# A change to a kernel

A Trainium2 kernel in raw Bass for eight cores. Each change is traced through the code before it is run; then its result is given, and at the end why.

## The inputs

From the reference program:

~~~python
D_MODEL = 1024
BATCH = 8
SEQ = 2048
DEPTH = 1
DEC_BATCH = 128
DEC_SEQ = 8
PAST_LEN = 16384
D_MIX = D_MODEL
D_LRU = D_MIX // 2
D_POOL = D_MIX - D_LRU
N_LRU_HEADS = 8
LRU_HEAD_DIM = D_LRU // N_LRU_HEADS
LRU_CONV = 4
LRU_C = 8.0
POOL_WINDOWS = (2, 4, 8, 16)
N_POOL_GROUPS = len(POOL_WINDOWS)
POOL_GROUP_DIM = D_POOL // N_POOL_GROUPS
POOL_BUF = max(POOL_WINDOWS) - 1
D_IN = 2 * D_LRU + D_POOL
D_FF = 3 * D_MODEL
FFN_CONV = 3
EPS = 1e-6
def setup_inputs(seed: int = 0) -> dict:
    key = jax.random.key(seed)
    ks = jax.random.split(key, 24)
    f32 = jnp.float32
    nrm = lambda k, shape, sc: jax.random.normal(k, shape, f32) * sc
    a0 = jax.random.uniform(ks[13], (DEPTH, D_LRU), f32, minval=0.9, maxval=0.999)
    return {
        "x_prompt": nrm(ks[0], (BATCH, SEQ, D_MODEL), 1.0),
        "x_sample": nrm(ks[1], (DEC_BATCH, DEC_SEQ, D_MODEL), 1.0),
        "state_lru_conv": nrm(ks[2], (DEPTH, DEC_BATCH, LRU_CONV - 1, D_LRU), 1.0),
        "state_lru_h": nrm(ks[3], (DEPTH, DEC_BATCH, D_LRU), 0.5),
        "state_pool": nrm(ks[4], (DEPTH, DEC_BATCH, POOL_BUF, D_POOL), 1.0),
        "state_ffn_conv": nrm(ks[5], (DEPTH, DEC_BATCH, FFN_CONV - 1, 2 * D_FF), 1.0),
        "norm1_g": 1.0 + nrm(ks[6], (DEPTH, D_MODEL), 0.05),
        "w_in": nrm(ks[7], (DEPTH, D_MODEL, D_IN), D_MODEL ** -0.5),
        "lru_conv_w": nrm(ks[8], (DEPTH, LRU_CONV, D_LRU), LRU_CONV ** -0.5),
        "lru_conv_b": nrm(ks[9], (DEPTH, D_LRU), 0.01),
        "lru_wa": nrm(ks[10], (DEPTH, N_LRU_HEADS, LRU_HEAD_DIM, LRU_HEAD_DIM), LRU_HEAD_DIM ** -0.5),
        "lru_ba": nrm(ks[11], (DEPTH, D_LRU), 0.01),
        "lru_wx": nrm(ks[12], (DEPTH, N_LRU_HEADS, LRU_HEAD_DIM, LRU_HEAD_DIM), LRU_HEAD_DIM ** -0.5),
        "lru_bx": nrm(ks[14], (DEPTH, D_LRU), 0.01),
        "lru_lambda": jnp.log(a0) - jnp.log1p(-a0),
        "pool_w": nrm(ks[15], (DEPTH, N_POOL_GROUPS, POOL_GROUP_DIM, POOL_GROUP_DIM), POOL_GROUP_DIM ** -0.5),
        "pool_scale": 0.5 + nrm(ks[16], (DEPTH, D_POOL), 0.05),
        "w_out": nrm(ks[17], (DEPTH, D_MIX, D_MODEL), D_MIX ** -0.5),
        "norm2_g": 1.0 + nrm(ks[18], (DEPTH, D_MODEL), 0.05),
        "ffn_up": nrm(ks[19], (DEPTH, D_MODEL, 2 * D_FF), D_MODEL ** -0.5),
        "ffn_conv_w": nrm(ks[20], (DEPTH, FFN_CONV, 2 * D_FF), FFN_CONV ** -0.5),
        "ffn_conv_b": nrm(ks[21], (DEPTH, 2 * D_FF), 0.01),
        "ffn_down": nrm(ks[22], (DEPTH, D_FF, D_MODEL), D_FF ** -0.5),
        "final_g": 1.0 + nrm(ks[23], (D_MODEL,), 0.05),
    }
~~~

## The kernel

This version passes the check below. Parts that the changes do not touch are left out, as marked.

~~~python
from contextlib import ExitStack
import numpy as np
import concourse.bass as bass
import concourse.mybir as mybir
from concourse.bass_utils import run_bass_kernel_spmd
F32 = mybir.dt.float32
BF16 = mybir.dt.bfloat16
AF = mybir.ActivationFunctionType
ALU = mybir.AluOpType
NCORES = 8
D = 1024
SEQ = 2048
NS = 16
# ... lines 14 to 16 left out
POOL_W = (2, 4, 8, 16)
# ... lines 18 to 25 left out
HCOLS = C_REST + SEQ - P0
SEG_P = (384, 448, 448, 448, 320)
NSEG = len(SEG_P)
N1_OF = ((0, 1, 2, 3), (4, 5, 6, 7), (8, 9, 10), (11, 12, 13, 14), (15, 16))
O_OF = ((0, 1, 2, 3), (4, 5, 6), (7, 8, 9, 10), (11, 12, 13), (14, 15, 16))
# ... lines 31 to 40 left out
ARENA_WORDS = 39840
# ... lines 42 to 56 left out
    def wait_ge(self, sem, value):
        if value > self.passed.get(sem.name, 0):
            self.e.wait_ge(sem, value)
            self.passed[sem.name] = value
SEM_NAMES = (
    "in_vecs", "in_ident", "in_g1", "in_g2", "in_gf", "in_stlc", "in_sth", "in_stpool", "in_stffn", "in_wa", "in_wx", "in_pw",
    "in_win0", "in_win1", "in_win2", "in_win3", "in_wout", "in_xa0", "in_xa1", "in_xa2", "in_xa3", "in_xb0", "in_xb1", "in_xb2",
    "in_up0", "in_up1", "in_wda", "in_wdb", "in_wdc0", "in_wdc1", "in_wdc2", "in_wdc3", "in_wdc4", "in_r0", "in_r1", "in_r2",
    "out_x0", "out_x1", "out_x2", "out_y0", "out_y1", "out_state", "out_ffn",
    "pe_n1", "pe_win", "pe_gate", "pe_pool", "pe_wout", "pe_n2", "pe_up", "pe_down",
    "a_lam", "a_n1sq", "a_h1T", "a_cid", "a_olc", "a_zp", "a_gz", "a_pout", "a_tanh", "a_exp", "a_sqrt", "a_n2sq", "a_h2T",
    "a_uid", "a_ge", "a_ysq",
    "v_zero", "v_der", "v_pw", "v_n1xn", "v_zxs", "v_tap", "v_stap", "v_fixs", "v_fix", "v_xcb", "v_f1", "v_f", "v_fs", "v_scan",
# ... lines 70 to 72 left out
def build_program():
# ... lines 74 to 93 left out
    sth_d = din("sth", [128, 4 * NS])
# ... lines 95 to 109 left out
    UP_NO = {step: u for u, step in enumerate(UP_ORDER)}
# ... lines 111 to 130 left out
    def number_n1(j):
        use_bank(("n1", j), "a_h1T", j + 1)
    def number_n2(j):
        use_bank(("n2", j), "a_h2T", j + 1)
# ... lines 135 to 142 left out
    def number_zp(k, cs):
        for c in cs:
            use_bank(("win", k, 4 + c), "a_zp", 4 * k + c + 1)
    def number_zg(k):
        for c in range(4):
            use_bank(("win", k, 8 + c), "a_gz", 4 * k + c + 1)
    def number_gates(k):
        for c in range(4):
            use_bank(("gate", k, c, "x"), "a_tanh", 8 * k + 2 * c + 1)
            use_bank(("gate", k, c, "a"), "a_tanh", 8 * k + 2 * c + 2)
    def number_pool(k):
        for c in range(4):
            use_bank(("pool", k, c), "a_pout", 4 * k + c + 1)
    def number_up(pr, si):
        u = up_no(pr, si)
        if si == 0:
            if len(freed_by) % 2:
                freed_by.append(None)
            use_bank(("up", u, 0), "v_ut", ut(pr, si, 7))
            use_bank(("up", u, 1), "v_ut", ut(pr, si, 10))
        else:
            use_two(("up", u, 0), "v_ut", ut(pr, si, 2))
            use_two(("up", u, 1), "v_ut", ut(pr, si, 4))
    for j in N1_OF[0]:
        number_n1(j)
    for k in range(NSEG):
        n1 = N1_OF[k + 1] if k + 1 < NSEG else ()
        o = O_OF[k - 1] if k > 0 else ()
        left = left_of(k)
# ... lines 172 to 196 stand in the diff
            for j in n1[3:]:
                number_n1(j)
        for j in o[1:3]:
            number_wout(j)
        for j in o[:1]:
            number_n2(j)
        if len(o) == 4:
            number_wout(o[3])
            number_n2(o[1])
    left, o = left_of(NSEG), O_OF[NSEG - 1]
    number_up(0, 1)
    number_n2(left[0])
    number_up(1, 1)
    number_n2(left[1])
    number_wout(o[0])
    number_wout(o[1])
    number_up(0, 0)
    number_n2(o[0])
    number_wout(o[2])
    number_n2(o[1])
    number_up(1, 0)
    number_n2(o[2])
# ... lines 219 to 223 left out
    with es:
# ... lines 225 to 245 left out
            def bf16(self, *shape):
                n = int(np.prod(shape))
                nw = (n + 1) // 2
                a = arena[:, self.off:self.off + nw].bitcast(BF16)[:, 0:n]
                self.off += nw
                assert self.off <= self.end, self.off
                return self.shaped(a, shape)
# ... lines 253 to 256 left out
                if len(shape) == 2:
                    return a.rearrange("p (a b) -> p a b", a=shape[0])
                if len(shape) == 3:
                    return a.rearrange("p (a b c) -> p a b c", a=shape[0], b=shape[1])
                return a.rearrange("p (a b c d) -> p a b c d", a=shape[0], b=shape[1], c=shape[2])
        cm = Carver(0, ARENA_WORDS)
        w_in_bf = cm.bf16(8, 1536)
        acc = [cm.f32(512) for _ in range(4)]
        tr = [cm.f32(512) for _ in range(4)]
        ti = [cm.f32(512) for _ in range(4)]
        a2 = [cm.f32(512) for _ in range(4)]
        gz = [cm.f32(512) for _ in range(4)]
        xcb = [cm.bf16(512) for _ in range(4)]
        zpe = [cm.bf16(4, 15 + 449) for _ in range(2)]
        zxs = cm.f32(4, NS, 3 + LS)
        zps = cm.bf16(4, NS, 15 + LS)
        wa_bd = cm.bf16(4, 128)
        wx_bd = cm.bf16(4, 128)
        pwb = cm.bf16(4, 128)
        pws = cm.bf16(4, 128)
        pwn = cm.bf16(4, 128)
        dvec = cm.f32(4, 16)
        ones16 = cm.f32(16)
        fixS = cm.f32(16)
        fixSd = cm.bf16(16)
        sth = cm.f32(4, NS)
        fs = cm.f32(NS)
        g2r = cm.f32(D)
        mixP_at = cm.off
        mixP = cm.bf16(4, HCOLS)
        w_out_bf = cm.bf16(8, D)
        xb = [cm.f32(D) for _ in range(3)]
        xn2 = [cm.bf16(D) for _ in range(2)]
        opool = cm.f32(4, 17, 15)
        olc = cm.f32(4, 17, 3)
        oh = cm.f32(4, 17)
        top_at = cm.off
        g1r = cm.f32(D)
        xn1 = [cm.bf16(D) for _ in range(2)]
        cs = Carver(mixP_at, mixP_at + 4 * HCOLS // 2)
        stpool = cs.f32(4, NS, 15)
        stlc = cs.f32(4, NS, 3)
        cf = Carver(0, ARENA_WORDS)
        acc_u = [cf.f32(2, LMAX) for _ in range(NACC)]
        offn = cf.f32(48, 17, 2)
        actT = cf.bf16(24, NTOK)
        wda = cf.bf16(WD_A, D)
        assert top_at + 48 * NS <= cf.off
        hc = cf.f32(48, NS, 2)
# ... lines 306 to 344 left out
        with nc.Block() as block:
            @block.sync
            def _(e):
                q = Eng(e)
                def load_xa(j):
                    if j >= 4:
                        q.wait_ge(s["v_n1xn"], j - 3)
                    e.dma_start(out=xa[:, j % 4, :], in_=x_rows(j)).then_inc(s["in_xa%d" % (j % 4)], 16)
                def load_xb(j):
                    if j >= 3:
                        q.wait_ge(s["out_x%d" % (j % 3)], 16 * (j // 3))
                        q.wait_ge(s["v_n2xn"], j - 2)
                    e.dma_start(out=xb[j % 3], in_=x_rows(j)).then_inc(s["in_xb%d" % (j % 3)], 16)
                def spill_x1(j):
                    q.wait_ge(s["v_x1"], j + 1)
                    e.dma_start(out=x1_d[128 * j:128 * j + 128, :], in_=xb[j % 3]).then_inc(s["out_x%d" % (j % 3)], 16)
                load_xa(0)
                e.dma_start(out=vecs[:, :], in_=vecs_d[:, :]).then_inc(s["in_vecs"], 16)
                load_xa(1)
                e.dma_start(out=g1r, in_=g1r_d[:, :]).then_inc(s["in_g1"], 16)
# ... lines 365 to 374 stand in the diff
                    load_xb(j)
                for k in range(NSEG + 1):
                    if k + 2 < NSEG:
                        for j in N1_OF[k + 2]:
                            load_xa(j)
                    if k == NSEG - 1:
                        q.wait_ge(s["v_n1xn"], NTILES)
                        q.wait_ge(s["pe_n1"], NTILES)
                        e.dma_start(out=hc.rearrange("p a b c -> p (a b c)"), in_=stffn_d[:, :]).then_inc(s["in_stffn"], 16)
                    if k > 0:
                        for j in O_OF[k - 1]:
                            spill_x1(j)
                            if j + 3 < NTILES:
                                load_xb(j + 3)
                q.wait_ge(s["p_olc"], 4)
                q.wait_ge(s["a_olc"], 4)
                e.dma_start(out=olc_d[:, :], in_=olc.rearrange("p a b c -> p (a b c)")).then_inc(s["out_state"], 16)
                q.wait_ge(s["v_oh"], 4 * NSEG)
                e.dma_start(out=oh_d[:, :], in_=oh.rearrange("p a b -> p (a b)")).then_inc(s["out_state"], 16)
                q.wait_ge(s["p_set"], 4)
# ... lines 395 to 418 left out
            def _(e):
# ... lines 420 to 426 left out
                q.wait_ge(s["v_zero"], 2)
# ... lines 428 to 443 left out
                e.dma_start(out=pwb, in_=pw_d.rearrange("g i j -> i g j")).then_inc(s["in_pw"], 16)
# ... lines 445 to 458 left out
                def mix(k, c):
# ... lines 460 to 464 left out
                    e.tensor_tensor(out=H[:, c, col:col + L], in0=a2[c][:, 0:L], in1=gz[c][:, 0:L], op=ALU.mult).then_inc(s["p_mix"], 1)
# ... lines 466 to 469 left out
                def state_terms():
# ... lines 471 to 473 left out
                    e.tensor_tensor(out=hc_tmp, in0=hc[:, :, :, 1], in1=w1, op=ALU.mult).then_inc(s["p_hc"], 1)
                    e.tensor_tensor(out=hc[:, :, :, 0], in0=hc[:, :, :, 0], in1=w0, op=ALU.mult).then_inc(s["p_hc"], 1)
                    q.wait_ge(s["p_hc"], 2)
                    e.tensor_tensor(out=hc[:, :, :, 0], in0=hc[:, :, :, 0], in1=hc_tmp, op=ALU.add).then_inc(s["p_hc"], 1)
                    e.tensor_tensor(out=hc[:, :, :, 1], in0=hc[:, :, :, 1], in1=w0, op=ALU.mult).then_inc(s["p_hc"], 1)
                def gate_mult(pr, si):
# ... lines 480 to 482 left out
                    e.tensor_tensor(out=actT[:, pr, c0:c0 + L], in0=acc_u[u % NACC][:, 0, 0:L], in1=acc_u[u % NACC][:, 1, 0:L],
                                    op=ALU.mult).then_inc(s["p_gm"], 1)
                for k in range(NSEG):
                    n1 = N1_OF[k + 1] if k + 1 < NSEG else ()
# ... lines 487 to 492 left out
                    if k > 0:
                        Lp = SEG_P[k - 1]
                        q.wait_ge(s["a_zp"], 4 * k)
                        if k > 1:
                            q.wait_ge(s["pe_pool"], 4 * (k - 1))
# ... lines 498 to 505 left out
                    for j in (n1 if k == 0 else n1[2:]):
                        rstd1(j)
                    for c in range(4):
# ... lines 509 to 512 left out
                        e.tensor_tensor(out=a2[c][:, 0:L], in0=tr[c][:, 0:L], in1=tr[c][:, 0:L], op=ALU.mult).then_inc(s["p_a2"], 1)
# ... lines 514 to 560 left out
            def _(e):
# ... lines 562 to 587 left out
                def n1_turn(j):
                    q.wait_ge(s["in_ident"], 16)
                    bk = bank(("n1", j)).bitcast(BF16)
                    q.wait_ge(s["v_n1xn"], j + 1)
                    for kc in range(8):
                        ins = e.transpose(out=bk[:, kc * 128:(kc + 1) * 128], in_=xn1[j % 2][:, kc * 128:(kc + 1) * 128], identity=ident[:, :])
                    ins.then_inc(s["pe_n1"], 1)
# ... lines 595 to 600 left out
                def w_in_mm(k, i):
                    h = seg_hist(k) if i < 4 else 0
                    m = (i, 8 + i - 4, 4 + i - 8)[i // 4]
                    L, col = seg_len(k), seg_col(k)
                    bk = bank(("win", k, i))
                    q.wait_ge(s["in_win%d" % (3 if i in (2, 3) else i // 4)], 16)
                    q.wait_ge(s["a_h1T"], N1_OF[k][-1] + 1)
                    if h:
                        q.wait_ge(s["p_gap"], 1)
                    for kc in range(8):
                        ins = e.matmul(bk[:, 0:L + h], lhsT=w_in_bf[:, kc, m * 128:(m + 1) * 128], rhs=H[:, kc, col - h:col + L],
                                       start=(kc == 0), stop=(kc == 7))
                    ins.then_inc(s["pe_win"], 1)
                def gates_mm(k):
                    q.wait_ge(s["in_wa"], 32)
                    q.wait_ge(s["in_wx"], 32)
                    for c in range(4):
                        for x, w in (("x", wx_bd), ("a", wa_bd)):
                            bk = bank(("gate", k, c, x))
                            q.wait_ge(s["v_xcb"], 4 * k + c + 1)
                            e.matmul(bk[:, 0:seg_len(k)], lhsT=w[:, c, :], rhs=xcb[c][:, 0:seg_len(k)], start=True, stop=True).then_inc(s["pe_gate"], 1)
                def pool_mm(k, c):
                    w, Lp = POOL_W[c], SEG_P[k]
                    bk = bank(("pool", k, c))
                    q.wait_ge(s["v_pw"], 8)
                    q.wait_ge(s["a_zp"], 4 * k + c + 1)
                    q.wait_ge(s["p_set"], 4)
                    if k > 0:
                        q.wait_ge(s["p_zh"], k)
                    src = zpe[k % 2][:, c, :]
                    for t in range(w):
                        e.matmul(bk[:, 0:Lp], lhsT=pws[:, c, :], rhs=src[:, 15 - t:15 - t + Lp], start=(t == 0), stop=False)
                    ins = e.matmul(bk[:, 0:Lp], lhsT=pwn[:, c, :], rhs=src[:, 15:15 + Lp], start=False, stop=(k > 0))
                    if k == 0:
                        q.wait_ge(s["v_fix"], c + 1)
                        e.matmul(bk[:, 0:16], lhsT=pwb[:, c, :], rhs=fixSd, start=False, stop=True)
                        out3 = as3(bk[:, Lp:Lp + NSAMP])
                        for t in range(w):
                            e.matmul(out3, lhsT=pws[:, c, :], rhs=zps[:, c, :, 15 - t:15 - t + LS], start=(t == 0), stop=False)
                        ins = e.matmul(out3, lhsT=pwn[:, c, :], rhs=zps[:, c, :, 15:15 + LS], start=False, stop=True)
                    ins.then_inc(s["pe_pool"], 1)
                def w_out_mm(k, j):
                    bk = two(("wout", j))
                    col = tile_col(j)
                    q.wait_ge(s["in_wout"], 16)
                    q.wait_ge(s["a_pout"], 4 * k + 4)
                    q.wait_ge(s["p_mix"], 4 * k + 4)
                    for half in range(2):
                        for kc in range(8):
                            at = H[:, kc, col:col + 128] if kc < 4 else mixP[:, kc - 4, col:col + 128]
                            ins = e.matmul(bk[:, half * 512:half * 512 + 512], lhsT=at, rhs=w_out_bf[:, kc, half * 512:half * 512 + 512],
                                           start=(kc == 0), stop=(kc == 7))
                    ins.then_inc(s["pe_wout"], 1)
                def up_mm(pr, si):
                    u, st = up_no(pr, si), pr // 2
                    q.wait_ge(s["in_up%d" % (st % 2)], 32 * (st // 2 + 1))
                    q.wait_ge(s["a_h2T"], (S_TILE + 1, 11, NTILES)[si])
                    q.wait_ge(s["p_gap"], 2)
                    for gv in range(2):
                        wt = upb[st % 2][:, gv, :, (pr % 2) * 128:(pr % 2) * 128 + 128]
                        if si == 0:
                            bk = bank(("up", u, gv))
                            for kc in range(8):
                                ins = e.matmul(bk, lhsT=wt[:, kc, :], rhs=H[:, kc, 0:512], start=(kc == 0), stop=(kc == 7))
                        else:
                            bk = two(("up", u, gv))
                            c0, n0 = C_REST + UP_C[si] - 512 - 2, UP_N[0]
                            for kc in range(8):
                                for i in range(2):
                                    ins = e.matmul(bk[:, SLOT_AT + n0 * i:SLOT_AT + n0 * i + UP_N[i]], lhsT=wt[:, kc, :],
                                                   rhs=H[:, kc, c0 + n0 * i:c0 + n0 * i + UP_N[i]], start=(kc == 0), stop=(kc == 7))
                        ins.then_inc(s["pe_up"], 1)
                for j in N1_OF[0]:
                    n1_turn(j)
                for k in range(NSEG):
                    n1 = N1_OF[k + 1] if k + 1 < NSEG else ()
                    o = O_OF[k - 1] if k > 0 else ()
                    left = left_of(k)
                    for i in range(4):
# ... lines 680 to 708 stand in the diff
                        for j in n1[3:]:
                            n1_turn(j)
                    for j in o[1:3]:
                        w_out_mm(k - 1, j)
                    for j in o[:1]:
                        n2_turn(j)
                    if len(o) == 4:
                        w_out_mm(k - 1, o[3])
                        n2_turn(o[1])
                left, o = left_of(NSEG), O_OF[NSEG - 1]
                up_mm(0, 1)
                n2_turn(left[0])
                up_mm(1, 1)
                n2_turn(left[1])
                w_out_mm(NSEG - 1, o[0])
                w_out_mm(NSEG - 1, o[1])
                up_mm(0, 0)
                n2_turn(o[0])
                w_out_mm(NSEG - 1, o[2])
                n2_turn(o[1])
# ... lines 729 to 752 left out
            def _(e):
# ... lines 754 to 765 left out
                def n1_out(j):
                    q.wait_ge(s["pe_n1"], j + 1)
                    bk = bank_of(("n1", j)).bitcast(BF16).rearrange("p (k n) -> p k n", k=8)
                    act(H[:, :, tile_col(j):tile_col(j) + 128], bk, AF.Copy).then_inc(s["a_h1T"], 1)
# ... lines 770 to 783 left out
                        q.wait_ge(s["v_f1"], 4 * (k - 1) + c + 1)
                    if k == NSEG - 1:
                        act(olc[:, c, 0, :], bk[:, h + L - 3:h + L], AF.Copy).then_inc(s["a_olc"], 1)
                    act(acc[c][:, 0:L], bk[:, h:h + L], AF.Identity, scale=vcol(V_CW, 12 + c), bias=vcol(V_CB, c)).then_inc(s["a_cid"], 1)
                def zp_out(k, c):
                    Lp = SEG_P[k]
                    bk = bank_of(("win", k, 4 + c))
                    q.wait_ge(s["pe_win"], 12 * k + 4 + c + 1)
                    if k >= 2:
                        q.wait_ge(s["pe_pool"], 4 * (k - 2) + c + 1)
                        q.wait_ge(s["p_zh"], k - 1)
                    if k == 0:
                        q.wait_ge(s["p_set"], 4)
                        act(zps[:, c, :, 15:15 + LS], as3(bk[:, Lp:Lp + NSAMP]), AF.Copy)
                        act(opool[:, c, 1:17, 7:15], as3(bk[:, Lp:Lp + NSAMP]), AF.Copy)
                    if k == NSEG - 1:
                        act(opool[:, c, 0, :], bk[:, Lp - 15:Lp], AF.Copy)
                    act(zpe[k % 2][:, c, 15:15 + Lp], bk[:, 0:Lp], AF.Copy).then_inc(s["a_zp"], 1)
                def gz_out(k, c):
                    L = seg_len(k)
                    q.wait_ge(s["pe_win"], 12 * k + 8 + c + 1)
# ... lines 805 to 814 stand in the diff
                        act(ti[c][:, 0:L], bank_of(("gate", k, c, "x"))[:, 0:L], AF.Tanh, scale=0.5, bias=dcol(D_HBX, c)).then_inc(s["a_tanh"], 1)
                        q.wait_ge(s["pe_gate"], 8 * k + 2 * c + 2)
                        act(tr[c][:, 0:L], bank_of(("gate", k, c, "a"))[:, 0:L], AF.Tanh, scale=0.5, bias=dcol(D_HBA, c)).then_inc(s["a_tanh"], 1)
                def decay(k):
                    L = seg_len(k)
                    for c in range(4):
                        q.wait_ge(s["a_tanh"], 8 * k + 2 * c + 2)
                        act(tr[c][:, 0:L], tr[c][:, 0:L], AF.Exp, scale=dcol(D_HC, c), bias=dcol(D_HC, c)).then_inc(s["a_exp"], 1)
                def root(k):
                    L = seg_len(k)
                    for c in range(4):
                        q.wait_ge(s["p_a2"], 4 * k + c + 1)
                        act(a2[c][:, 0:L], a2[c][:, 0:L], AF.Sqrt, scale=-1.0, bias=1.0).then_inc(s["a_sqrt"], 1)
                def pool_out(k, c):
                    L, col = seg_len(k), seg_col(k)
                    q.wait_ge(s["pe_pool"], 4 * k + c + 1)
                    q.wait_ge(s["p_set"], 4)
                    act(mixP[:, c, col:col + L], bank_of(("pool", k, c))[:, 0:L], AF.Identity, scale=vcol(V_PS, c)).then_inc(s["a_pout"], 1)
                n1_sq(0)
                n1_sq(1)
                n1_out(0)
                n1_sq(2)
                n1_out(1)
                n1_sq(3)
                n1_out(2)
                n1_out(3)
                def up_id(pr, si, gv):
                    u, L, h, ch = up_no(pr, si), UP_L[si], UP_H[si], gv * 24 + pr
                    bk = up_bank(pr, si, gv)
                    q.wait_ge(s["pe_up"], 2 * u + gv + 1)
                    if u >= NACC:
                        q.wait_ge(s["p_gm"], u - NACC + 1)
                    ins = act(acc_u[u % NACC][:, gv, 0:L], bk[:, h:h + L], AF.Identity, scale=vcol(V_FCW, 96 + ch), bias=vcol(V_FCB, ch))
                    if si == 0:
                        ins = act(offn[:, ch, 1:17, :], as3(bk[:, P0:P0 + NSAMP])[:, :, LS - 2:LS], AF.Copy)
                    if si == 2:
                        ins = act(offn[:, ch, 0, :], bk[:, h + L - 2:h + L], AF.Copy)
                    ins.then_inc(s["a_uid"], 1)
                def up_gelu(pr, si):
                    u, L = up_no(pr, si), UP_L[si]
                    q.wait_ge(s["v_ut"], ut(pr, si, UT_G[si]))
                    act(acc_u[u % NACC][:, 0, 0:L], acc_u[u % NACC][:, 0, 0:L], AF.Gelu_apprx_tanh).then_inc(s["a_ge"], 1)
                for k in range(NSEG):
                    n1 = N1_OF[k + 1] if k + 1 < NSEG else ()
                    o = O_OF[k - 1] if k > 0 else ()
                    left = left_of(k)
                    for c in range(4):
# ... lines 862 to 874 stand in the diff
                        for j in n1[1:2]:
# ... lines 876 to 907 stand in the diff
                        n2_out(j)
                    for j in o[2:3]:
                        n2_sq(j)
                    if len(o) == 4:
                        n2_out(o[1])
                        n2_sq(o[3])
                    if k + 2 < NSEG:
                        for j in N1_OF[k + 2][:2]:
                            n1_sq(j)
                left, o = left_of(NSEG), O_OF[NSEG - 1]
                q.wait_ge(s["p_hc"], 4)
                up_id(0, 1, 0)
                n2_out(left[0])
                up_id(0, 1, 1)
                up_id(1, 1, 0)
                n2_out(left[1])
                up_gelu(0, 1)
                up_id(1, 1, 1)
                n2_sq(o[0])
                up_gelu(1, 1)
# ... lines 928 to 952 left out
            def _(e):
                q = Eng(e)
                e.memset(wa_bd, 0.0).then_inc(s["v_zero"], 1)
                e.memset(wx_bd, 0.0).then_inc(s["v_zero"], 1)
                q.wait_ge(s["in_vecs"], 16)
                e.tensor_scalar(out=der[:, 0:8], in0=vecs[:, V_BA:V_BA + 8], scalar1=0.5, scalar2=None, op0=ALU.mult).then_inc(s["v_der"], 1)
                q.wait_ge(s["a_lam"], 2)
                e.tensor_scalar(out=der[:, 8:12], in0=stats[:, 160:164], scalar1=-4.0, scalar2=None, op0=ALU.mult).then_inc(s["v_der"], 1)
                def n1_xn(j):
                    q.wait_ge(s["in_g1"], 16)
                    q.wait_ge(s["p_n1r"], 2 * j + 2)
                    e.scalar_tensor_tensor(out=xn1[j % 2], in0=xa[:, j % 4, :], scalar=stat(0, j, 2), in1=g1r, op0=ALU.mult,
                                           op1=ALU.mult).then_inc(s["v_n1xn"], 1)
# ... lines 966 to 969 left out
                def n2_xn(j):
                    q.wait_ge(s["in_g2"], 16)
                    q.wait_ge(s["p_n2r"], 2 * j + 2)
                    e.scalar_tensor_tensor(out=xn2[j % 2], in0=xb[j % 3], scalar=stat(1, j, 2), in1=g2r, op0=ALU.mult,
                                           op1=ALU.mult).then_inc(s["v_n2xn"], 1)
                def taps(k):
                    Lp, h = SEG_P[k], seg_hist(k)
                    for j in (2, 1, 0):
                        sh = 3 - j
                        for c in range(4):
# ... lines 980 to 984 left out
                            if h:
                                o_, i_ = acc[c][:, 0:Lp], bk[:, h - sh:h - sh + Lp]
                            else:
                                o_, i_ = acc[c][:, sh:Lp], bk[:, 0:Lp - sh]
                            e.scalar_tensor_tensor(out=o_, in0=i_, scalar=vcol(V_CW, j * 4 + c), in1=o_, op0=ALU.mult, op1=ALU.add).then_inc(s["v_tap"], 1)
                def sample_taps():
                    for j in (2, 1, 0):
                        for c in range(4):
                            q.wait_ge(s["v_zxs"], c + 1)
                            q.wait_ge(s["p_set"], 2)
                            if j < 2:
                                q.wait_ge(s["v_stap"], 4 * (1 - j) + c + 1)
                            o_ = as3(acc[c][:, P0:P0 + NSAMP])
                            e.scalar_tensor_tensor(out=o_, in0=zxs[:, c, :, j:j + LS], scalar=vcol(V_CW, j * 4 + c), in1=o_, op0=ALU.mult,
                                                   op1=ALU.add).then_inc(s["v_stap"], 1)
                def cast(k):
                    for c in range(4):
                        q.wait_ge(s["v_tap"], 12 * k + 8 + c + 1)
                        if k == 0:
                            q.wait_ge(s["v_stap"], 8 + c + 1)
# ... lines 1005 to 1013 stand in the diff
                def recurrence(k, c2):
                    L, Lp = seg_len(k), SEG_P[k]
                    for c in c2:
                        q.wait_ge(s["a_sqrt"], 4 * k + c + 1)
                        q.wait_ge(s["v_f1"], 4 * k + c + 1)
                        e.scalar_tensor_tensor(out=ti[c][:, 0:L], in0=ti[c][:, 0:L], scalar=0.5, in1=a2[c][:, 0:L], op0=ALU.mult,
                                               op1=ALU.mult).then_inc(s["v_f"], 1)
                    for c in c2:
                        q.wait_ge(s["v_f"], 4 * k + c + 1)
                        if k == 0:
                            first_a = as3(tr[c][:, P0:L])[:, :, 0]
                            first_f = as3(ti[c][:, P0:L])[:, :, 0]
                            q.wait_ge(s["in_sth"], 16)
                            if c > 0:
                                q.wait_ge(s["v_fs"], 3 * c)
                            e.tensor_tensor(out=fs, in0=first_a, in1=sth[:, c, :], op=ALU.mult).then_inc(s["v_fs"], 1)
                            q.wait_ge(s["v_fs"], 3 * c + 1)
                            e.tensor_tensor(out=first_f, in0=first_f, in1=fs, op=ALU.add).then_inc(s["v_fs"], 1)
                            e.memset(first_a, 0.0).then_inc(s["v_fs"], 1)
                            q.wait_ge(s["v_fs"], 3 * c + 3)
                        else:
                            q.wait_ge(s["v_oh"], 4 * (k - 1) + c + 1)
                        e.tensor_tensor_scan(out=a2[c][:, 0:L], data0=tr[c][:, 0:L], data1=ti[c][:, 0:L],
                                             initial=0.0 if k == 0 else oh[:, c, 0:1], op0=ALU.mult, op1=ALU.add).then_inc(s["v_scan"], 1)
                        q.wait_ge(s["v_scan"], 4 * k + c + 1)
                        if k == 0:
                            e.tensor_copy(out=oh[:, c, 1:17], in_=as3(a2[c][:, P0:L])[:, :, LS - 1])
                        e.tensor_copy(out=oh[:, c, 0:1], in_=a2[c][:, Lp - 1:Lp]).then_inc(s["v_oh"], 1)
                def pool_fix():
                    for c in range(4):
                        q.wait_ge(s["a_zp"], c + 1)
                        if c > 0:
                            q.wait_ge(s["v_fix"], c)
                            q.wait_ge(s["pe_pool"], c)
                        e.tensor_tensor_scan(out=fixS, data0=ones16, data1=zpe[0][:, c, 15:31], initial=0.0, op0=ALU.mult,
                                             op1=ALU.add).then_inc(s["v_fixs"], 1)
                        q.wait_ge(s["v_fixs"], c + 1)
                        e.tensor_tensor(out=fixSd, in0=fixS, in1=dvec[:, c, :], op=ALU.mult).then_inc(s["v_fix"], 1)
                n1_xn(0)
                n1_xn(1)
                e.memset(ones16, 1.0)
                for i, w in enumerate(POOL_W):
                    for t in range(w - 1):
                        e.memset(dvec[:, i, t:t + 1], 1.0 / (t + 1) - 1.0 / w)
                    ins = e.memset(dvec[:, i, w - 1:16], 0.0)
# ... lines 1059 to 1068 stand in the diff
                    if k == 0:
                        for c in range(4):
                            q.wait_ge(s["a_cid"], c + 1)
                            e.tensor_copy(out=zxs[:, c, :, 3:3 + LS], in_=as3(bank_of(("win", 0, c))[:, P0:P0 + NSAMP])).then_inc(s["v_zxs"], 1)
                    taps(k)
# ... lines 1074 to 1089 stand in the diff
                        n2_xn(j)
                    recurrence(k, (0, 1))
                    for j in o[2:3]:
                        x1_add(j)
                    for j in o[1:2]:
                        n2_xn(j)
                    recurrence(k, (2, 3))
                    for j in o[2:3]:
                        n2_xn(j)
                    if len(o) == 4:
                        x1_add(o[3])
                        n2_xn(o[3])
                    if k + 2 < NSEG:
                        for j in N1_OF[k + 2][:2]:
                            n1_xn(j)
                def tap(o_, i_, a, ch):
                    e.scalar_tensor_tensor(out=o_, in0=i_, scalar=vcol(V_FCW, a * 48 + ch), in1=o_, op0=ALU.mult, op1=ALU.add).then_inc(s["v_ut"], 1)
                def up_first(pr):
                    u = up_no(pr, 0)
                    n0 = ut(pr, 0, 0)
                    ac = acc_u[u % NACC]
# ... lines 1111 to 1152 left out
                for j in range(NTILES):
# ... lines 1154 to 1158 left out
                    e.scalar_tensor_tensor(out=yb[j % 2], in0=xr[j % 3], scalar=stat(2, j, 2), in1=gfr, op0=ALU.mult,
                                           op1=ALU.mult).then_inc(s["v_yst"], 1)
# ... lines 1161 to 1164 left out
def kernel(x_prompt, x_sample, state_lru_conv, state_lru_h, state_pool, state_ffn_conv,
# ... lines 1166 to 1191 left out
    for c in range(NCORES):
# ... lines 1193 to 1197 left out
        m["sth"] = np.ascontiguousarray(slh[s0:s1].reshape(NS, 4, 128).transpose(2, 1, 0)).reshape(128, -1)
# ... lines 1199 to 1230 left out
~~~

## The check

Each version is built for the chip and then run in the instruction-level simulator with its race detector on. The run must end, and the outputs must be finite and agree with the reference within bounds. A version can fail by a data race, a semaphore race, a deadlock, NaN or inf, wrong values, a read of memory that it has not written, or a refusal by the build. The simulator fills memory that was never written with NaN and refuses most reads of bytes that still belong to an earlier tile.

## Change 1, to the kernel above

~~~diff
--- before.py
+++ after.py
@@ -172,25 +172,30 @@
         number_zx(k)
         for j in left[:1]:
             number_n2(j)
+        number_zp(k, (0, 1))
+        for j in left[1:]:
+            number_n2(j)
         if k > 0:
             for j in n1[:1]:
                 number_n1(j)
-        number_zp(k, (0, 1))
-        for j in left[1:]:
-            number_n2(j)
         number_zp(k, (2, 3))
         if k > 0:
             for j in n1[1:2]:
                 number_n1(j)
-        number_pool(k)
-        number_gates(k)
-        if k > 0:
+        if k == 0:
+            number_zg(k)
+            number_gates(k)
+            for j in n1[:2]:
+                number_n1(j)
+            number_pool(k)
+            for j in n1[2:]:
+                number_n1(j)
+        else:
+            number_pool(k)
+            number_gates(k)
             for j in n1[2:3]:
                 number_n1(j)
-        number_zg(k)
-        if k == 0:
-            for j in n1:
-                number_n1(j)
+            number_zg(k)
         for j in o[:1]:
             number_wout(j)
         if k > 0:
@@ -365,10 +370,12 @@
                 load_xa(2)
                 load_xa(3)
                 e.dma_start(out=stlc.rearrange("p a b c -> p (a b c)"), in_=stlc_d[:, :]).then_inc(s["in_stlc"], 16)
+                q.wait_ge(s["in_win0"], 16)
                 e.dma_start(out=stpool.rearrange("p a b c -> p (a b c)"), in_=stpool_d[:, :]).then_inc(s["in_stpool"], 16)
-                e.dma_start(out=sth.rearrange("p a b -> p (a b)"), in_=sth_d[:, :]).then_inc(s["in_sth"], 16)
+                q.wait_ge(s["in_win1"], 16)
                 for j in N1_OF[1]:
                     load_xa(j)
+                e.dma_start(out=sth.rearrange("p a b -> p (a b)"), in_=sth_d[:, :]).then_inc(s["in_sth"], 16)
                 q.wait_ge(s["in_win2"], 16)
                 e.dma_start(out=g2r, in_=g2r_d[:, :]).then_inc(s["in_g2"], 16)
                 for j in range(3):
@@ -680,29 +687,36 @@
                         w_in_mm(k, i)
                     for j in left[:1]:
                         n2_turn(j)
-                    if k > 0:
-                        for j in n1[:1]:
-                            n1_turn(j)
                     for i in (4, 5):
                         w_in_mm(k, i)
                     for j in left[1:]:
                         n2_turn(j)
+                    if k > 0:
+                        for j in n1[:1]:
+                            n1_turn(j)
                     for i in (6, 7):
                         w_in_mm(k, i)
                     if k > 0:
                         for j in n1[1:2]:
                             n1_turn(j)
-                    for c in range(4):
-                        pool_mm(k, c)
-                    gates_mm(k)
-                    if k > 0:
+                    if k == 0:
+                        for i in range(8, 12):
+                            w_in_mm(k, i)
+                        gates_mm(k)
+                        for j in n1[:2]:
+                            n1_turn(j)
+                        for c in range(4):
+                            pool_mm(k, c)
+                        for j in n1[2:]:
+                            n1_turn(j)
+                    else:
+                        for c in range(4):
+                            pool_mm(k, c)
+                        gates_mm(k)
                         for j in n1[2:3]:
                             n1_turn(j)
-                    for i in range(8, 12):
-                        w_in_mm(k, i)
-                    if k == 0:
-                        for j in n1:
-                            n1_turn(j)
+                        for i in range(8, 12):
+                            w_in_mm(k, i)
                     for j in o[:1]:
                         w_out_mm(k - 1, j)
                     if k > 0:
@@ -805,10 +819,10 @@
                     if k > 0:
                         q.wait_ge(s["p_mix"], 4 * (k - 1) + c + 1)
                     act(gz[c][:, 0:L], bank_of(("win", k, 8 + c))[:, 0:L], AF.Gelu_apprx_tanh).then_inc(s["a_gz"], 1)
-                def gates(k):
+                def gates(k, cs):
                     L = seg_len(k)
                     q.wait_ge(s["v_der"], 2)
-                    for c in range(4):
+                    for c in cs:
                         q.wait_ge(s["pe_gate"], 8 * k + 2 * c + 1)
                         if k > 0:
                             q.wait_ge(s["v_scan"], 4 * (k - 1) + c + 1)
@@ -862,13 +876,13 @@
                         conv_id(k, c)
                     for j in left[:1]:
                         n2_out(j)
-                    if k > 0:
-                        for j in n1[:1]:
-                            n1_out(j)
                     zp_out(k, 0)
                     zp_out(k, 1)
                     for j in left[1:]:
                         n2_out(j)
+                    if k > 0:
+                        for j in n1[:1]:
+                            n1_out(j)
                     zp_out(k, 2)
                     zp_out(k, 3)
                     if k > 0:
@@ -876,32 +890,37 @@
                             n1_out(j)
                         for j in n1[2:]:
                             n1_sq(j)
-                    for c in range(4):
-                        pool_out(k, c)
-                    gates(k)
-                    if k > 0:
-                        for j in n1[2:3]:
-                            n1_out(j)
-                    for c in range(4):
-                        gz_out(k, c)
                     if k == 0:
+                        for c in range(4):
+                            gz_out(k, c)
                         n1_sq(n1[0])
                         n1_sq(n1[1])
-                    decay(k)
-                    if k == 0:
+                        gates(k, (0, 1))
                         n1_out(n1[0])
                         n1_sq(n1[2])
                         n1_out(n1[1])
                         n1_sq(n1[3])
+                        gates(k, (2, 3))
+                        n1_out(n1[2])
+                        n1_out(n1[3])
+                        decay(k)
+                        for c in range(4):
+                            pool_out(k, c)
+                    else:
+                        for c in range(4):
+                            pool_out(k, c)
+                        gates(k, range(4))
+                        for j in n1[2:3]:
+                            n1_out(j)
+                        for c in range(4):
+                            gz_out(k, c)
+                        decay(k)
                     for j in o[:1]:
                         n2_sq(j)
                     if k > 0:
                         for j in n1[3:]:
                             n1_out(j)
                     root(k)
-                    if k == 0:
-                        n1_out(n1[2])
-                        n1_out(n1[3])
                     for j in o[1:2]:
                         n2_sq(j)
                     for j in o[:1]:
@@ -1005,9 +1024,9 @@
                         else:
                             q.wait_ge(s["pe_gate"], 8 * (k - 1) + 2 * c + 2)
                         e.tensor_copy(out=xcb[c][:, 0:seg_len(k)], in_=acc[c][:, 0:seg_len(k)]).then_inc(s["v_xcb"], 1)
-                def f1(k):
+                def f1(k, cs):
                     L = seg_len(k)
-                    for c in range(4):
+                    for c in cs:
                         q.wait_ge(s["a_tanh"], 8 * k + 2 * c + 1)
                         e.scalar_tensor_tensor(out=ti[c][:, 0:L], in0=ti[c][:, 0:L], scalar=1.0, in1=acc[c][:, 0:L], op0=ALU.add,
                                                op1=ALU.mult).then_inc(s["v_f1"], 1)
@@ -1059,10 +1078,11 @@
                 ins.then_inc(s["v_zero"], 1)
                 n1_xn(2)
                 n1_xn(3)
-                q.wait_ge(s["in_pw"], 16)
-                for i, w in enumerate(POOL_W):
-                    e.tensor_scalar(out=pws[:, i, :], in0=pwb[:, i, :], scalar1=1.0 / w, scalar2=None, op0=ALU.mult).then_inc(s["v_pw"], 1)
-                    e.tensor_scalar(out=pwn[:, i, :], in0=pwb[:, i, :], scalar1=-1.0, scalar2=None, op0=ALU.mult).then_inc(s["v_pw"], 1)
+                def pool_weights():
+                    q.wait_ge(s["in_pw"], 16)
+                    for i, w in enumerate(POOL_W):
+                        e.tensor_scalar(out=pws[:, i, :], in0=pwb[:, i, :], scalar1=1.0 / w, scalar2=None, op0=ALU.mult).then_inc(s["v_pw"], 1)
+                        e.tensor_scalar(out=pwn[:, i, :], in0=pwb[:, i, :], scalar1=-1.0, scalar2=None, op0=ALU.mult).then_inc(s["v_pw"], 1)
                 for k in range(NSEG):
                     n1 = N1_OF[k + 1] if k + 1 < NSEG else ()
                     o = O_OF[k - 1] if k > 0 else ()
@@ -1074,16 +1094,20 @@
                     if k == 0:
                         sample_taps()
                     cast(k)
-                    if k > 0:
+                    if k == 0:
+                        pool_weights()
+                        q.wait_ge(s["v_zero"], 3)
+                        pool_fix()
+                        n1_xn(n1[0])
+                        n1_xn(n1[1])
+                        f1(k, (0, 1))
+                        n1_xn(n1[2])
+                        n1_xn(n1[3])
+                        f1(k, (2, 3))
+                    else:
                         for j in n1[2:]:
                             n1_xn(j)
-                    if k == 0:
-                        q.wait_ge(s["v_zero"], 3)
-                        pool_fix()
-                    f1(k)
-                    if k == 0:
-                        for j in n1:
-                            n1_xn(j)
+                        f1(k, range(4))
                     for j in o[:2]:
                         x1_add(j)
                     for j in o[:1]:
~~~

### Trace

1. The hunks in order.
 - Numbering: for k = 0 the PSUM order becomes zx, zp, zg, gates, two n1, pool, two n1. For k > 0, n1[:1] moves behind zp(0,1) and left[1:].
 - SP: new waits on `in_win0` and `in_win1`; the `sth` load moves behind load_xa(4..7).
 - PE: the same reorder as the numbering, on `pe_win`, `pe_gate`, `pe_n1`, `pe_pool`.
 - ACT `gates(k, cs)` gains a subset of c.
 - ACT loop: for k = 0, gz_out comes first, gates is split around n1_out, and pool_out follows decay.
 - DVE `f1(k, cs)` gains a subset.
 - DVE: the `pws`/`pwn` scaling becomes `pool_weights()`, called after cast(0).
 - DVE loop: for k = 0 the order is pool_weights, pool_fix, n1_xn(4), n1_xn(5), f1(0,1), n1_xn(6), n1_xn(7), f1(2,3).

2. Does the numbering still match the PE order? At k = 0, PE issues w_in 0–3, 4–7, 8–11, gates (x then a per c), n1_turn(4), n1_turn(5), pool 0–3, n1_turn(6), n1_turn(7). The numbering lists the same sequence; `left_of` is not printed, but both sides loop over it alike. For k > 0 both put n1[:1] after left[1:]. The sequences agree.

3. Bank frees at k = 0, taking eight banks in rotation (the body of `use_bank` is left out). n1 0–3 take entries 0–3, zx 4–7, zp 8–11, zg 12–15, gates 16–23, n1 4 and 5 entries 24 and 25, pool 26–29, n1 6 and 7 entries 30 and 31. Entry 24 then follows gate (0,x), freed at `a_tanh` 1; entry 25 follows gate (0,a), `a_tanh` 2. Pool entries follow gates c = 1 and c = 2, `a_tanh` 3–6. ACT issues gates(0,(0,1)) before n1_out(4), and gates(0,(2,3)) before n1_out(6), so these waits form no cycle on ACT by themselves.

4. SP waits. `in_win0` and `in_win1` are the load semaphores that w_in_mm also awaits at 16; their issuing lines are left out. load_xa(4..7) needs `v_n1xn` 1..4, supplied by n1_xn(0..3) ahead of the DVE loop. `sth` is read only in recurrence(0) behind `q.wait_ge(s["in_sth"], 16)`. Nothing in the printed SP lines before `sth` needs recurrence, so the later load is covered.

5. Moved weight scaling. `pws` and `pwn` are read by pool_mm behind `q.wait_ge(s["v_pw"], 8)`, and pool_weights increments `v_pw` twice for each of four i, 8 in all. `in_pw` guards `pwb`. DVE reaches the call after cast(0), whose printed waits are `v_tap` and `v_stap` at k = 0. No read precedes the write.

6. What must DVE pass to leave pool_fix? The lines are:
`q.wait_ge(s["a_zp"], c + 1)`, for c > 0 `q.wait_ge(s["v_fix"], c)` and `q.wait_ge(s["pe_pool"], c)`, and between scan and product `q.wait_ge(s["v_fixs"], c + 1)`.
Trip c = 0: `a_zp` ≥ 1, scan into fixS, `v_fixs` 1, product into fixSd, `v_fix` 1. Trip c = 1: `a_zp` ≥ 2, `v_fix` ≥ 1 and `pe_pool` ≥ 1. There is one fixSd buffer, so trip 1 may overwrite it only after the pool matmul of c = 0 has read it. Hence DVE stands inside pool_fix until PE has finished pool_mm(0,0). The last trip needs `pe_pool` 3.

7. When does PE reach pool_mm(0,0)? In the new k = 0 branch PE runs w_in 8–11, `gates_mm(k)`, then `for j in n1[:2]: n1_turn(j)`, then the pool loop. n1 is N1_OF[1] = (4, 5, 6, 7). n1_turn(4) has `q.wait_ge(s["v_n1xn"], j + 1)`, so `v_n1xn` ≥ 5; n1_turn(5) needs ≥ 6. `pe_pool` is incremented only by the last matmul of pool_mm, and PE's stream issues in program order, so it stays 0 until both turns pass.

8. Who raises `v_n1xn` to 5? Only n1_xn increments it. Calls ahead of the DVE loop are n1_xn(0), (1), (2), (3), giving 4. In the k = 0 trip the lines between the loop head and the branch are all printed: zxs copies, taps, sample_taps, cast. The next call is `n1_xn(n1[0])`, and it stands after `pool_fix()`. The VectorE queue is a strict FIFO, as the Trainium skill's TensorE page states, and a wait in its stream holds what follows, so n1_xn(4) cannot start ahead of pool_fix.

9. Does this close into a cycle? DVE: pool_fix c = 1 waits for `pe_pool` ≥ 1 with value 0. PE: n1_turn(4) waits for `v_n1xn` ≥ 5 with value 4, ahead of pool_mm(0,0). Could `Eng.wait_ge` skip either wait? It skips only a value already passed on that engine; `passed` for `pe_pool` on DVE begins at 0, and PE has passed at most 4 on `v_n1xn`. Neither is elided. In the old order PE ran all of segment 0's pool_mm before gates and any n1_turn of tiles 4 to 7, which let pool_fix finish; the change moved two turns in front and left n1_xn(4) and n1_xn(5) behind pool_fix. The cycle needs no timing condition.

10. Can both engines reach these points? PE needs `v_xcb` 4 for the gates, and cast precedes pool_fix on DVE. zg needs its zx banks, released during taps on the likely reading. ACT's gz_out, n1_sq(4), n1_sq(5) and gates(0,1) depend on neither blocked count. ACT then halts in n1_out(4), where `pe_n1` ≥ 5 is wanted. If some earlier wait held PE instead, `pe_pool` would still be 0.

11. Remaining places. f1(0,(0,1)) precedes the reuse of xn1[0] by n1_xn(6) and needs only `a_tanh` 1 and 3. Late pool_out writes mixP behind `p_set` 4. The `gates` and `f1` ranges cover each c once, so `a_tanh` and `v_f1` keep their values. No race was found on the printed lines executed before the stall; the lines of rstd1 and of the Pool branch are left out.

12. Weighing: the only finding is the DVE–PE cycle in segment 0, certain on every schedule: pool_fix c = 1 against n1_turn(4). The forecast is a deadlock, met before any output of segment 0 is complete.

Verdict before the run: it deadlocks (chance of passing: 2 in 100).

### Result

The version deadlocked.

~~~text
DeadlockException: Deadlock detected!
simulate(): machine quiescent with 5 timeline(s) still parked — deadlock:
  Core 0: DVE waits for PE, PE waits for DVE.
  Core 0: DVE is stuck at I-6643 (EventSemaphore, just before kernel.py:1067): pe_pool (Sem146) is 0 and must be >= 1. PE I-1102 (Matmult, kernel.py:647) would add 1, but comes 29 instructions after I-1073, where PE is stuck; 19 more instructions would add to it.
  Core 0: PE is stuck at I-1073 (EventSemaphore, just before kernel.py:600): v_n1xn (Sem170) is 4 and must be >= 5. DVE I-6660 (TensorScalarPtr, kernel.py:983) would add 1, but comes 17 instructions after I-6643, where DVE is stuck; 12 more instructions would add to it.
  Core 0: SP is stuck at I-70 (EventSemaphore, just before kernel.py:357): v_n1xn (Sem170) is 4 and must be >= 5. DVE I-6660 (TensorScalarPtr, kernel.py:983) would add 1, but comes 17 instructions after I-6643, where DVE is stuck; 12 more instructions would add to it.
  Core 0: PL is stuck at I-294 (EventSemaphore, just before kernel.py:441): a_n1sq (Sem152) is 6 and must be >= 7. ACT I-5406 (Activation, kernel.py:770) would add 1, but comes 3 instructions after I-5403, where ACT is stuck; 10 more instructions would add to it.
  Core 0: ACT is stuck at I-5403 (EventSemaphore, just before kernel.py:770): pe_n1 (Sem143) is 4 and must be >= 5. PE I-1081 (Matmult, kernel.py:600) would add 1, but comes 8 instructions after I-1073, where PE is stuck; 12 more instructions would add to it.
~~~

## Trying a fix

Step 9 found this cycle: DVE awaits `pe_pool` 1 in `pool_fix()`; PE awaits `v_n1xn` 5 in `n1_turn(4)`. SP, Pool and ACT follow. Calling `n1_xn(4)` and `n1_xn(5)` before `pool_fix()` supplies 5 and 6 and keeps the change's PSUM order.

~~~diff
--- before.py
+++ after.py
@@ -1098,7 +1098,7 @@
                         pool_weights()
                         q.wait_ge(s["v_zero"], 3)
-                        pool_fix()
                         n1_xn(n1[0])
                         n1_xn(n1[1])
+                        pool_fix()
                         f1(k, (0, 1))
                         n1_xn(n1[2])
~~~

`n1_xn(4)` and `n1_xn(5)` need `p_n1r` 10 and 12, from squares that ACT issues before `gates(k, (0, 1))`; Pool already stood at `a_n1sq` 7, past these. ACT then reaches `a_tanh` 6 for the pool banks without `pool_fix()`. Counts and space stay the same. The risk is a left-out wait, such as reuse of `xn1`, or a race in later segments that the stall hid. Chance of passing: 88 in 100.

The patched version passed the check.

The run confirms that the segment 0 cycle is gone and the check met no second fault behind it; the patched version was not run on a chip. The patch cures the fault. It gives up the first `pool_fix()` trip ahead of `n1_xn(4)` and `n1_xn(5)`, which needs no `pe_pool`. Pool's stop at `a_n1sq` 7 is in the message; that `p_n1r` had by then reached 10 and 12 rests on the left-out body of `rstd1`, and the `a_tanh` 6 for the banks on that of `use_bank`.

## Why change 1 failed

The deciding rule comes from the code and the skill's FIFO rule named in step 8: a wait holds what follows it in its engine's stream, so two streams must not each keep the other's awaited increment behind their own wait. Before the change, PE ran every `pool_mm` of segment 0 ahead of any turn of tiles 4 to 7, so `pool_fix()` could finish first. A chip would hang too, since the waits are real semaphore waits; not run.

The trace in hindsight. Steps 6 to 9 decided it, and the message bears them out. Step 10 also holds on where ACT halts. Step 3 rested on eight banks in rotation with `use_bank` left out, and step 10 on "the likely reading" of the zx release; the message settles that PE did reach the `v_n1xn` wait. Step 11's absence of races covered only printed lines up to the stall. The failing run does not settle it; the patched version passed with the race detector on.

To carry over. When a change moves work ahead of an increment that another engine awaits, check whether the moved work needs, directly or through a third engine, anything that the waiting engine issues only behind that wait. Here the moved work was two turns on PE, and the awaited count was the one that frees the single `fixSd`.
